# A change to a kernel

A Trainium2 kernel in raw Bass. Each change is traced through the code before it is run; then its result is given, and at the end why.

## The inputs

From the reference program:

~~~python
D_MODEL = 1024
BATCH = 1
SEQ = 1024
DEPTH = 1
BRANCH_WIDTH = D_MODEL // 2
HEAD_DIM = 64
N_BRANCH = 4
CONV_WIDTH_A = BRANCH_WIDTH
CONV_K = 3
NSA_HEADS = BRANCH_WIDTH // HEAD_DIM
NSA_KV_GROUPS = 2
NSA_REP = NSA_HEADS // NSA_KV_GROUPS
NSA_WIDTH = NSA_HEADS * HEAD_DIM
KV_WIDTH = NSA_KV_GROUPS * HEAD_DIM
CMP_BLOCK = 32
CMP_STRIDE = 16
SLC_BLOCK = 64
SLC_TOPN = 16
WIN = 512
Q_BLOCK = 128
NEG = -1e30
FORCE = 1e6
POOL_WINDOWS = (2, 4, 8, 16)
POOL_GROUPS = len(POOL_WINDOWS)
POOL_GROUP_DIM = BRANCH_WIDTH // POOL_GROUPS
POOL_WIDTH = BRANCH_WIDTH
SGU_CHUNK = 128
SGU_GROUPS = 4
SGU_WIDTH = BRANCH_WIDTH
SGU_GROUP_DIM = SGU_WIDTH // SGU_GROUPS
D_FF = 2816
FF_CONV_K = 3
RMS_EPS = 1e-6
IN_SPLITS = (CONV_WIDTH_A, CONV_WIDTH_A, CONV_WIDTH_A, NSA_WIDTH, 6 * KV_WIDTH, 3 * NSA_HEADS,
             POOL_WIDTH, 2 * SGU_WIDTH, N_BRANCH * D_MODEL)
N_IN = sum(IN_SPLITS)
kernel_name = 'hybrid_gated_parallel_mixer'
_drawn_inputs = setup_inputs
def setup_inputs(seed: int = 0) -> dict:
    key = jax.random.key(seed)
    k = jax.random.split(key, 20)
    f32 = jnp.float32
    nrm = lambda kk, shape: jax.random.normal(kk, shape, f32)
    L = DEPTH
    return {
        'x': nrm(k[0], (BATCH, SEQ, D_MODEL)),
        'norm1_g': 1.0 + 0.1 * nrm(k[1], (L, D_MODEL)),
        'w_in': nrm(k[2], (L, D_MODEL, N_IN)) * D_MODEL ** -0.5,
        'conv_a_w': nrm(k[3], (L, CONV_K, CONV_WIDTH_A)) * CONV_K ** -0.5,
        'qk_norm_g': 1.0 + 0.1 * nrm(k[4], (L, 4, HEAD_DIM)),
        'cmp_pe': 0.5 * nrm(k[5], (L, 2, CMP_BLOCK, HEAD_DIM)),
        'cmp_w1': nrm(k[6], (L, 2, CMP_BLOCK * HEAD_DIM, HEAD_DIM)) * (CMP_BLOCK * HEAD_DIM) ** -0.5,
        'cmp_w2': nrm(k[7], (L, 2, HEAD_DIM, HEAD_DIM)) * HEAD_DIM ** -0.5,
        'pool_w': nrm(k[8], (L, POOL_GROUPS, POOL_GROUP_DIM, POOL_GROUP_DIM)) * POOL_GROUP_DIM ** -0.5,
        'pool_scale': 1.0 + 0.1 * nrm(k[9], (L, POOL_WIDTH)),
        'sgu_norm_g': 1.0 + 0.1 * nrm(k[10], (L, SGU_WIDTH)),
        'sgu_w': nrm(k[11], (L, SGU_GROUPS, SGU_CHUNK, SGU_CHUNK)) * SGU_CHUNK ** -0.5,
        'sgu_b': 1.0 + 0.1 * nrm(k[12], (L, SGU_GROUPS, SGU_CHUNK)),
        'w_branch': nrm(k[13], (L, N_BRANCH, BRANCH_WIDTH, D_MODEL)) * BRANCH_WIDTH ** -0.5,
        'w_o': nrm(k[14], (L, D_MODEL, D_MODEL)) * D_MODEL ** -0.5,
        'norm2_g': 1.0 + 0.1 * nrm(k[15], (L, D_MODEL)),
        'w_up': nrm(k[16], (L, D_MODEL, 2 * D_FF)) * D_MODEL ** -0.5,
        'conv_ff_w': nrm(k[17], (L, FF_CONV_K, D_FF)) * FF_CONV_K ** -0.5,
        'w_down': nrm(k[18], (L, D_FF, D_MODEL)) * D_FF ** -0.5,
    }
def setup_inputs(seed=0):
    import zlib
    import numpy as np
    out = dict(_drawn_inputs(seed))
    spreads = {}
    factors = {'qk_norm_g': 8.0, 'sgu_norm_g': 2.76}
    for name, (base, spread) in spreads.items():
        noise = np.random.default_rng([zlib.crc32(name.encode()), seed]).standard_normal(out[name].shape)
        drawn = base * np.exp(spread * noise) if base else spread * noise
        out[name] = __import__('jax').numpy.asarray(drawn.astype(out[name].dtype))
    for name, factor in factors.items():
        out[name] = (out[name] * factor).astype(out[name].dtype)
    return out
~~~

## The kernel

This version passes the check below. Parts that the changes do not touch are left out, as marked.

~~~python
from contextlib import ExitStack
import numpy as np
import concourse.bass as bass
from concourse import mybir
ALU = mybir.AluOpType
ACT = mybir.ActivationFunctionType
F32 = mybir.dt.float32
F32R = mybir.dt.float32r
BF16 = mybir.dt.bfloat16
AX = mybir.AxisListType.X
P = 128
S = 1024
DM = 1024
BW = 512
# ... lines 15 to 17 left out
CMP_STRIDE = 16
CMP_BLOCK = 32
WIN = 512
D_FF = 2816
# ... lines 22 to 24 left out
TT = S // P
KT = DM // P
BK = BW // P
FT = D_FF // P
HALF = 512
NCMP = (S - CMP_BLOCK) // CMP_STRIDE + 1
CW = NCMP + 1
L16 = CMP_BLOCK // 2
KV = GROUPS * HD
COL_Q = 3 * BW
COL_KV = COL_Q + BW
# ... lines 36 to 46 left out
CHAIN_TURN = 8 * TT + 11 + 2 * 3 * TT + 1
C_CA = 0
# ... lines 49 to 56 stand in the diff
    def enter(self, i, per_turn):
        self.base, self.at, self.per_turn = i * per_turn, self.n, per_turn
    def leave(self, turns):
        assert self.n - self.at == self.per_turn, (self.n - self.at, self.per_turn)
        self.n, self.base = self.at + turns * self.per_turn, 0
# ... lines 62 to 64 left out
    def wait(self):
        self.eng.wait_ge(self.sem, self.base + self.n)
    def link(self, ins):
# ... lines 68 to 74 stand in the diff
    if n > 0:
        eng.wait_ge(semaphore, base + n)
TILE_ORDER = list(range(TT - 1, -1, -1))
COMPRESS = (3, 6, 10)
def attention_tasks():
    tasks = []
    for i in TILE_ORDER:
        first = max(0, i - WIN // P)
# ... lines 83 to 103 left out
    slots, at = [], 0
    for u in range(len(units) + LAG + 4):
        slot = dict(n=u, pieces=[], unit=None, values=None, turn=None, sum=None, final=None, evacuate=None)
# ... lines 107 to 115 left out
        for n, last in enumerate(last_unit):
# ... lines 117 to 127 left out
def build(nc, x, norm1_g, w_in, conv_a_w, qk_norm_g, cmp_pe, cmp_w1, cmp_w2, pool_w, pool_scale,
# ... lines 129 to 133 left out
    for slot in slots:
# ... lines 135 to 139 left out
    with ExitStack() as ctx:
        def place(name, at_kb, shape, dt):
            return nc.alloc_sbuf_tensor_at(name, shape, dt, offset=SBUF_BASE + int(at_kb * KB))
        def sem(name):
            return ctx.enter_context(nc.semaphore(name))
        actT_h = place("actT_h", 0, [P, KT, S], F32R)
        actT_l = place("actT_l", 32, [P, KT, S], F32R)
# ... lines 147 to 151 left out
        raw = place("raw", 96, [P, 2, 1024], F32)
# ... lines 153 to 199 left out
        sgu_g = place("sgu_g", 160, [P, BW], F32)
        sgu_bias = place("sgu_bias", 162, [P, BK, P], F32)
        sgu_w32 = place("sgu_w32", 164, [P, BK, P], F32)
# ... lines 203 to 208 left out
        wo_h = place("wo_h", 160, [P, KT, DM], F32R)
        wo_l0 = place("wo_l0", 192, [P, 2, DM], F32R)
        wo_l2 = place("wo_l2", 64, [P, KT - 2, DM], F32R)
        x2a = place("x2a", 202.5, [P, 4, TT], F32)
# ... lines 213 to 225 stand in the diff
            t = place(name, cur[0], shape, dt)
# ... lines 227 to 235 left out
        chan = small("chan", [P, CHAN])
# ... lines 237 to 258 left out
        bank = ctx.enter_context(nc.psum_tensor("bank", [P, 8, HALF], F32))
        flat = bank[:, :, :].rearrange("p b n -> p (b n)")
# ... lines 261 to 271 left out
        xT_done = sem("xT_done")
        norm_loaded = sem("norm_loaded")
        xh_done = sem("xh_done")
        xl_done = sem("xl_done")
# ... lines 276 to 316 left out
        pl_done = sem("pl_done")
        mm_done = sem("mm_done")
        freed = sem("freed")
# ... lines 320 to 323 left out
        obl_done = sem("obl_done")
# ... lines 325 to 335 left out
        sguc_loaded = sem("sguc_loaded")
# ... lines 337 to 349 left out
        mgh_done = sem("mgh_done")
# ... lines 351 to 364 stand in the diff
        passed = sem("passed")
# ... lines 366 to 381 left out
        def turned_tile(first_bank, t):
# ... lines 383 to 388 stand in the diff
            sp.dma_start(x_in[:, 0, :], x[0, 0:P, :]).then_inc(x_loaded[0], 16)
            sp.dma_start(norm1_b[:, :], norm1_g[0].partition_broadcast(P)).then_inc(norm_loaded, 16)
            for t in range(1, TT):
                sp.dma_start(x_in[:, t, :], x[0, t * P:(t + 1) * P, :]).then_inc(x_loaded[t], 16)
            for at, src, n in ((C_CA, conv_a_w[0].rearrange("j c -> (j c)"), 3 * BK),
                               (C_CF, conv_ff_w[0].rearrange("j c -> (j c)"), 3 * FT), (C_PS, pool_scale[0], BK)):
                sp.dma_start(chan_rows[at:at + n, :], src.rearrange("(k p) -> k p", p=P)).then_inc(const_loaded, 16)
# ... lines 396 to 401 left out
            for g in range(GROUPS):
# ... lines 403 to 405 left out
                for c in SPLIT_ORDER:
# ... lines 407 to 409 left out
                    elif c < 6:
                        if g and c == 2:
                            sp.wait_ge(qkT_done, g * TT)
                        for k in range(2):
                            kt = 2 * (c - 2) + k
                            cols = w_in[0, kt * P:(kt + 1) * P, COL_KV:COL_KV + 6 * KV].rearrange("p (j n) -> p j n", n=KV)
# ... lines 416 to 428 left out
            def load(m, slot, dst, src):
                sp.wait_ge(pl_done, m + 1)
                sp.sem_inc(passed, 1)
                sp.dma_start(dst, src).then_inc(piece_loaded[slot], 16)
            def ring_piece(slot, k=KT):
                return raw[:, slot, 0:k * P].rearrange("p (k n) -> p k n", k=k)
# ... lines 435 to 441 left out
            def sp_value(v):
                return v if isinstance(v, int) else sp.snap(v)
            with sp.Fori(0, KT // 2) as t:
                load_merge(1, t, PIECE["merge1"])
            for c in range(3 * BK):
                col = (BW, 2 * BW, 0)[c % 3] + (c // 3) * P
# ... lines 448 to 453 left out
            for c in range(BK):
                if c == 1:
                    sp.wait_ge(v_mm, TT)
                    sp.dma_start(pool_w32[:, :, :], pool_w[0].rearrange("g c d -> c g d")).then_inc(poolw_loaded, 16)
# ... lines 458 to 463 stand in the diff
                load_merge(3, t, PIECE["merge3"])
            for c in range(KT):
                load(PIECE["wo"] + c, c % 2, raw[:, c % 2, :], w_o[0, c * P:(c + 1) * P, :])
            sp.wait_ge(mgl_done, 1)
            sp.dma_start(norm2_b[:, :], norm2_g[0].partition_broadcast(P)).then_inc(norm_loaded, 16)
# ... lines 469 to 486 stand in the diff
        def _(pool):
# ... lines 488 to 494 left out
            nc.gpsimd.affine_select(out=ident[:, :], in_=ident[:, :], compare_op=ALU.not_equal, fill=1.0,
                                    base=0, pattern=[[-1, P]], channel_multiplier=1).then_inc(consts_made, 1)
            nc.gpsimd.affine_select(out=tri[:, :], in_=tri[:, :], compare_op=ALU.is_ge, fill=NEG,
                                    base=0, pattern=[[-1, P]], channel_multiplier=1).then_inc(consts_made, 1)
            nc.gpsimd.affine_select(out=wstart[:, :], in_=wstart[:, :], compare_op=ALU.is_gt, fill=NEG,
                                    base=0, pattern=[[1, P]], channel_multiplier=-1).then_inc(consts_made, 1)
            nc.gpsimd.affine_select(out=cmask[:, :, :], in_=cmask[:, :, :], compare_op=ALU.is_ge, fill=NEG,
                                    base=1 - CMP_BLOCK, pattern=[[P, TT], [-CMP_STRIDE, CW]],
                                    channel_multiplier=1).then_inc(consts_made, 1)
            nc.gpsimd.affine_select(out=any31[:, :], in_=any31[:, :], compare_op=ALU.is_ge, fill=0.0,
                                    base=1 - CMP_BLOCK, pattern=[[0, 1]], channel_multiplier=1).then_inc(consts_made, 1)
            pool.wait_ge(consts_made, 11)
            nc.gpsimd.tensor_copy(identb[:, :], ident[:, :]).then_inc(consts_made, 1)
            with pool.Fori(0, GROUPS) as g:
# ... lines 509 to 516 left out
                for slot in slots:
# ... lines 518 to 528 left out
                    if slot["sum"] is not None:
# ... lines 530 to 532 left out
                        nc.gpsimd.tensor_tensor(o[0], o[0], o[1], ALU.add).then_inc(pool_chain, 1)
                        pool.wait_ge(pool_chain, g * TT + i + 1)
                        nc.gpsimd.tensor_tensor(o[0], o[0], o[2], ALU.add).then_inc(summed, 1)
                pool.wait_ge(ol_done, g * TT + TT)
# ... lines 537 to 550 stand in the diff
                act.wait_ge(x_loaded[t], 16)
                if t:
# ... lines 553 to 650 left out
            def high_ring(turn, per, m, c, slot):
                act.wait_ge(piece_loaded[slot], turn * (per // 2 * 16) + (m // 2 * 16 + 16))
                act.wait_ge(mm_done, turn * per + (c + 1))
                nc.scalar.activation(ring_h[:, slot, :], raw[:, slot, :], ACT.Copy).then_inc(ph_done, 1)
# ... lines 655 to 742 left out
            with act.Fori(0, KT // 2 - 1) as t:
                merge(3, t, PIECE["merge3"], CHUNK["merge3"], 3 * KT)
            merge(3, KT // 2 - 1, PIECE["merge3"], CHUNK["merge3"], 3 * KT, last=True)
            act.wait_ge(mm_done, 2 + CHUNK["ff"] - 1)
            for k in range(KT):
# ... lines 748 to 754 stand in the diff
                    act.wait_ge(sq_done, TT + t)
                nc.scalar.activation(squares2[:, :], x2[:, t, :], ACT.Square, accum_out=ssq[:, t:t + 1]).then_inc(sq_done, 1)
            def root(t0, t1, count):
                act.wait_ge(xa_done, TT + count)
                nc.scalar.activation(x2a[:, 1, t0:t1], x2a[:, 0, t0:t1], ACT.Sqrt).then_inc(xr_done, 1)
# ... lines 760 to 762 left out
            for t in range(TT):
                if t < 4:
                    sum_of_squares(4 + t)
                act.wait_ge(xT_done, TT + t + 1)
# ... lines 767 to 794 stand in the diff
            def inverse_root(a, root, y, t, n, root_done, count):
                dve.wait_ge(root_done, count)
                ch.link(nc.vector.reciprocal(y, root))
                ch.link(nc.vector.tensor_tensor(t, y, y, ALU.mult))
                ch.link(nc.vector.tensor_tensor(t, t, a, ALU.mult))
                ch.link(nc.vector.tensor_scalar(t, t, -0.5, 1.5, ALU.mult, ALU.add))
# ... lines 801 to 807 stand in the diff
            ch.link(nc.vector.tensor_copy(vc_h[:, 0:HD], zc[0:CW, 0:HD]))
            ch.link(nc.vector.tensor_copy(vc_l[:, :], zc[0:CW, 0:HD + 1]))
            ch.link(nc.vector.tensor_scalar(vc_h[:, HD:HD + 1], zc[0:CW, 0:1], 1.0, None, ALU.add))
# ... lines 811 to 960 left out
            def low_ring(turn, m, slot):
                low(turn, 4, m, ring_l[:, slot, :], raw[:, slot, :], ring_h[:, slot, :])
# ... lines 963 to 981 left out
            def own(semaphore, value):
                dve.wait_ge(semaphore, value)
# ... lines 984 to 1104 left out
            def merged_low(k):
                own(acc_done, 2 + 3 * KT + k + 1)
                dve.wait_ge(mgh_done, k + 1)
                nc.vector.tensor_tensor(actT_l[:, k, :], merged[:, k, :], actT_h[:, k, :].bitcast(F32),
                        ALU.subtract).then_inc(mgl_done, 1)
                low(0, 4, PIECE["wo"] + k, wo_low(k), raw[:, k % 2, :], wo_h[:, k, :])
            def first_merged():
                merged_low(0)
                merged_low(1)
# ... lines 1114 to 1120 stand in the diff
                nc.vector.scalar_tensor_tensor(xn2[:, t % 2, :], x2[:, t, :], x2a[:, 2, t:t + 1], norm2_b[:, :],
                                               ALU.mult, ALU.mult).then_inc(xn_done, 1)
            def residual(t):
                dve.wait_ge(x_loaded[t], 32)
                dve.wait_ge(wo_mm, t + 1)
                b = 2 * (t % 4) if t < 4 else 2 * (t % 2)
                nc.vector.tensor_tensor(x2[:, t, :], x2[:, t, :], flat[:, b * HALF:(b + 2) * HALF],
                        ALU.add).then_inc(x2_done, 1)
# ... lines 1129 to 1140 left out
            for t in range(TT):
# ... lines 1142 to 1144 left out
                cols = slice(t * P, (t + 1) * P)
                nc.vector.tensor_tensor(actT_l[:, :, cols], turned_tile(4, t), actT_h[:, :, cols].bitcast(F32),
                                        ALU.subtract).then_inc(xl_done, 1)
                if t + 2 < TT:
# ... lines 1149 to 1198 stand in the diff
            for t in range(TT):
# ... lines 1200 to 1378 left out
            def chunk(turn, m, c, slot, k_tiles, ah, al, tile, normed_tiles=False):
                pe.wait_ge(pl_done, turn * 4 + (2 + m + 1))
                pe.wait_ge(freed, turn * 4 + (c + 1))
                product(k_tiles, lambda k: ring_h[:, slot, k * P:(k + 1) * P], lambda k: ring_l[:, slot, k * P:(k + 1) * P],
                        ah, al, 2 * tile, normed_tiles).then_inc(mm_done, 1)
# ... lines 1384 to 1474 left out
            def turn_normed(t):
                pe.wait_ge(xn_done, TT + t + 1)
                if t < 2:
                    pe.wait_ge(x2_done, t + 3)
                else:
                    pe.wait_ge(xl_done, TT + t - 1)
                for k in range(KT):
                    ins = nc.tensor.transpose(bank[:, 4 + 2 * (t % 2) + k // 4, (k % 4) * P:(k % 4 + 1) * P],
                                              xn2[:, t % 2, k * P:(k + 1) * P], ident[:, :])
                ins.then_inc(xT_done, 1)
            for t in range(TT - 3):
                if t < 4:
                    pe.wait_ge(x2_done, t + 1 if t < 2 else t + 3)
# ... lines 1488 to 1528 stand in the diff
        arrays[f"in_{name}"] = a
        args.append(nc.dram_tensor(f"in_{name}", a.shape, mybir.dt.from_np(a.dtype), kind="ExternalInput").ap())
    args.append(nc.dram_tensor("out_0", (1, S, DM), F32, kind="ExternalOutput").ap())
    build(nc, *args)
    return run(nc, [arrays], core_ids=[0]).results[0]["out_0"]
~~~

## The check

Each version is built for the chip and then run in the instruction-level simulator with its race detector on. The run must end, and the outputs must be finite and agree with the reference within bounds. A version can fail by a data race, a semaphore race, a deadlock, NaN or inf, wrong values, a read of memory that it has not written, or a refusal by the build. The simulator fills memory that was never written with NaN and refuses most reads of bytes that still belong to an earlier tile.

## Change 1, to the kernel above

~~~diff
--- before.py
+++ after.py
@@ -49,8 +49,13 @@
 C_CF = C_CA + 3 * BK
 C_PS = C_CF + 3 * FT
 CHAN = C_PS + BK
+DMA_SCRATCH = 2048
 SBUF_BASE = 16512
+SBUF_LOW = (DMA_SCRATCH - 16384) / 1024
 KB = 1024
+DIRECT = 2
+SEVENS = FT - DIRECT
+NB = 4
 class Chain:
     def __init__(self, eng, sem):
         self.eng, self.sem, self.n, self.base, self.at = eng, sem, 0, 0, 0
@@ -68,7 +73,7 @@
         self.mark(ins)
         self.wait()
 STAGES = (("merge1", 16, 16), ("conv", 12, 12), ("merge0", 16, 16), ("v", 4, 0), ("pool", 4, 4), ("merge2", 16, 16),
-          ("u", 4, 4), ("merge3", 16, 16), ("wo", 8, 0), ("ff", 2 * FT, 2 * FT))
+          ("u", 4, 4), ("merge3", 16, 16), ("wo", 8, 0), ("ff", 0, 0))
 PIECE = {name: sum(n for _, n, _ in STAGES[:i]) for i, (name, _, _) in enumerate(STAGES)}
 CHUNK = {name: sum(n for _, _, n in STAGES[:i]) for i, (name, _, _) in enumerate(STAGES)}
 def after(eng, semaphore, base, n):
@@ -213,13 +218,20 @@
         xn2 = place("xn2", 88, [P, 2, DM], F32)
         norm2_b = place("norm2_b", 152, [P, DM], F32)
         squares2 = place("squares2", 156, [P, DM], F32)
-        wd_raw = place("wd_raw", 64, [P, 2, DM], F32)
-        wd_h = place("wd_h", 72, [P, 2, DM], F32R)
-        wd_l = place("wd_l", 80, [P, 2, DM], F32R)
-        ffc = place("ffc", 88, [P, 2, S], F32)
-        ffa_h = place("ffa_h", 152, [P, 2, S], F32R)
-        ffa_l = place("ffa_l", 160, [P, 2, S], F32R)
-        ffg = place("ffg", 168, [P, 2, S + 2], F32)
+        block_h = place("block_h", 104, [P, NB, HALF], F32R)
+        block_l = place("block_l", 112, [P, NB, HALF], F32R)
+        ffc = place("ffc", 64, [P, S], F32)
+        ffa_h = place("ffa_h", 68, [P, S], F32R)
+        ffa_l = place("ffa_l", 72, [P, S], F32R)
+        wd_raw = place("wd_raw", 84, [P, DM], F32)
+        wd_h = place("wd_h", 88, [P, DM], F32R)
+        wd_l = place("wd_l", 92, [P, DM], F32R)
+        ffd = place("ffd", 200, [P, HALF], F32)
+        side = [place(f"side{i}", -6 + 2 * i, [P, HALF], F32) for i in range(3)]
+        t1_h, t1_l, t2_h, t2_l, t3_h, t3_l, t4_h, t4_l = (
+            place(name, at, [P, 4, HALF], F32R) for name, at in (
+                ("t1_h", SBUF_LOW), ("t1_l", 76), ("t2_h", 152), ("t2_l", 160), ("t3_h", 168), ("t3_l", 176),
+                ("t4_h", 184), ("t4_l", 192)))
         cur = [202.75]
         def small(name, shape, dt=F32):
             n = int(np.prod(shape[1:])) * (2 if dt == BF16 else 4)
@@ -351,14 +363,29 @@
         mgl_done = sem("mgl_done")
         wo_mm = sem("wo_mm")
         x2_done = sem("x2_done")
-        gcopy_done = sem("gcopy_done")
-        ffc_done = sem("ffc_done")
+        fw_loaded = sem("fw_loaded")
+        side_done = sem("side_done")
+        fh_done = sem("fh_done")
+        fl_done = sem("fl_done")
+        f_mm = sem("f_mm")
+        fhalf_mm = sem("fhalf_mm")
+        seed_done = sem("seed_done")
+        fe_done = sem("fe_done")
+        upper_done = sem("upper_done")
+        other_done = sem("other_done")
+        tap_done = sem("tap_done")
+        conv_done = sem("conv_done")
         silu_done = sem("silu_done")
+        gated_up = sem("gated_up")
         ffh_done = sem("ffh_done")
         ffl_done = sem("ffl_done")
-        wd_loaded = [sem("wd_loaded0"), sem("wd_loaded1")]
+        wd_loaded = sem("wd_loaded")
         wdh_done = sem("wdh_done")
         wdl_done = sem("wdl_done")
+        whole_done = sem("whole_done")
+        tdiff_done = sem("tdiff_done")
+        th_done = sem("th_done")
+        tl_done = sem("tl_done")
         d_mm = sem("d_mm")
         d_done = sem("d_done")
         out_done = sem("out_done")
@@ -383,6 +410,18 @@
             b = first_bank + 2 * (t % 2)
             return bank[:, b:b + 2, :].rearrange("p b (k n) -> p (b k) n", n=P)
         MIXED = ((), (0, 1, 2, 3), (4, 5, 6, 7), ())
+        raw_block = [raw[:, i // 2, i % 2 * HALF:(i % 2 + 1) * HALF] for i in range(4)]
+        operand_of = (side[0][:, :], raw_block[0], side[2][:, :], raw_block[1], side[1][:, :], raw_block[3], side[2][:, :])
+        side_of = {0: 1, 2: 3, 4: 2, 6: 4}
+        def corner(a, k0, half):
+            return a[:, k0:k0 + 4, half * HALF:(half + 1) * HALF]
+        b11, b12, b21, b22 = ((corner(actT_h, 4 * i, j), corner(actT_l, 4 * i, j)) for i in range(2) for j in range(2))
+        t1, t2, t3, t4 = ((h[:, :, :], l[:, :, :]) for h, l in ((t1_h, t1_l), (t2_h, t2_l), (t3_h, t3_l), (t4_h, t4_l)))
+        def first_op(u):
+            return u * 4 if isinstance(u, int) and u <= DIRECT else u * 7 - DIRECT * 3
+        def tap(u, j):
+            at = u + (C_CF + j * FT)
+            return chan[:, at:at + 1] if isinstance(u, int) else chan[:, bass.ds(at, 1)]
         block = ctx.enter_context(nc.Block())
         @block.sync
         def _(sp):
@@ -458,6 +497,11 @@
                 load(PIECE["pool"] + c, c % 2, ring_piece(c % 2), w_in_k[:, :, COL_POOL + c * P:COL_POOL + (c + 1) * P])
             with sp.Fori(0, KT // 2) as t:
                 load_merge(2, t, PIECE["merge2"])
+            sp.wait_ge(obl_done, 2 * BK)
+            sp.dma_start(sgu_g[:, :], sgu_norm_g[0].partition_broadcast(P)).then_inc(sguc_loaded, 16)
+            sp.dma_start(sgu_bias[:, :, :].rearrange("p g t -> p (g t)"),
+                         sgu_b[0].rearrange("g t -> (g t)").partition_broadcast(P)).then_inc(sguc_loaded, 16)
+            sp.dma_start(sgu_w32[:, :, :], sgu_w[0].rearrange("g t s -> t g s")).then_inc(sguc_loaded, 16)
             for c in range(BK):
                 load(PIECE["u"] + c, c % 2, ring_piece(c % 2), w_in_k[:, :, COL_SGU + c * P:COL_SGU + (c + 1) * P])
             with sp.Fori(0, KT // 2) as t:
@@ -469,18 +513,35 @@
             for t in range(TT):
                 sp.wait_ge(mgl_done, t + 1)
                 sp.dma_start(x2[:, t, :], x[0, t * P:(t + 1) * P, :]).then_inc(x_loaded[t], 16)
-            with sp.Fori(0, FT // 2) as t:
-                cols = [sp.snap((t * 2 + a) * P + up * D_FF) for a in range(2) for up in range(2)]
-                rows = [sp.snap(t * (2 * P * DM) + a * P * DM) for a in range(2)]
-                for c in range(4):
-                    load(t * 4 + (PIECE["ff"] + c), c % 2, ring_piece(c % 2),
-                         w_up[0].rearrange("(k p) n -> p k n", p=P)[:, :, bass.ds(cols[c], P)])
-                for a in range(2):
-                    sp.wait_ge(wdl_done, t * 2 + (a + 1))
-                    sp.dma_start(wd_raw[:, a, :], w_down[0].rearrange("r n -> (r n)")[bass.ds(rows[a],
-                            P * DM)].rearrange("(p n) -> p n", p=P)).then_inc(wd_loaded[a], 16)
+            w_up_k = w_up[0].rearrange("(k p) n -> p k n", p=P)
+            w_down_flat = w_down[0].rearrange("r n -> (r n)")
+            def up_columns(u):
+                for i, col in enumerate((u * P, u * P + D_FF)):
+                    at = bass.ds(sp_value(col), P)
+                    sp.dma_start(ring_piece(i), w_up_k[:, :, at]).then_inc(fw_loaded, 16)
+            def down_rows(u):
+                at = bass.ds(sp_value(u * (P * DM)), P * DM)
+                sp.dma_start(wd_raw[:, :], w_down_flat[at].rearrange("(p n) -> p n", p=P)).then_inc(wd_loaded, 16)
+            sp.wait_ge(pl_done, 2 + PIECE["ff"])
+            up_columns(0)
+            sp.wait_ge(wo_mm, TT)
+            down_rows(0)
+            sp.wait_ge(fl_done, 4)
+            up_columns(1)
+            sp.wait_ge(wdl_done, 1)
+            down_rows(1)
+            sp.wait_ge(fl_done, 8)
+            up_columns(2)
+            with sp.Fori(0, SEVENS - 1) as t:
+                sp.wait_ge(wdl_done, t + DIRECT)
+                down_rows(t + DIRECT)
+                sp.wait_ge(fl_done, t * 7 + (4 * DIRECT + 6))
+                sp.wait_ge(side_done, t * 4 + 4)
+                up_columns(t + (DIRECT + 1))
+            sp.wait_ge(wdl_done, FT - 1)
+            down_rows(FT - 1)
             for t in range(TT):
-                sp.wait_ge(d_done, 2 + (FT // 2 - 1) * TT + t + 1)
+                sp.wait_ge(d_done, 2 + (FT - 1) * TT + t + 1)
                 sp.dma_start(out[0, t * P:(t + 1) * P, :], x2[:, t, :]).then_inc(out_done, 16)
             sp.wait_ge(out_done, 16 * TT)
         @block.gpsimd
@@ -537,14 +598,45 @@
             pool.wait_ge(v_mm, TT)
             nc.gpsimd.iota(pool_t16[:, :], pattern=[[1, 16]], base=1, channel_multiplier=0,
                            allow_small_or_imprecise_dtypes=True).then_inc(iota_done, 1)
-            pool.wait_ge(obl_done, 2 * BK)
-            pool.dma_start(sgu_g[:, :], sgu_norm_g[0].partition_broadcast(P)).then_inc(sguc_loaded, 16)
-            pool.dma_start(sgu_bias[:, :, :].rearrange("p g t -> p (g t)"),
-                           sgu_b[0].rearrange("g t -> (g t)").partition_broadcast(P)).then_inc(sguc_loaded, 16)
-            pool.dma_start(sgu_w32[:, :, :], sgu_w[0].rearrange("g t s -> t g s")).then_inc(sguc_loaded, 16)
             pool.wait_ge(sguc_loaded, 48)
             nc.gpsimd.affine_select(out=sgu_w32[:, :, :], in_=sgu_w32[:, :, :], compare_op=ALU.is_ge, fill=0.0,
                                     base=0, pattern=[[0, BK], [-1, P]], channel_multiplier=1).then_inc(sguw_masked, 1)
+            def whole(out_, b, k):
+                return nc.gpsimd.tensor_tensor(out_, b[0][:, k, :].bitcast(F32), b[1][:, k, :].bitcast(F32), ALU.add)
+            def minus(out_, a, b):
+                return nc.gpsimd.tensor_tensor(out_, a, b, ALU.subtract)
+            s0, s1, s2 = (x[:, :] for x in side)
+            pool.wait_ge(xl_done, 2 * TT)
+            for k in range(4):
+                pool.wait_ge(whole_done, 2 * k + 2)
+                minus(s0, s1, s0).then_inc(tdiff_done, 1)
+                if k:
+                    pool.wait_ge(tl_done, 4 * k - 1)
+                    pool.wait_ge(tdiff_done, 6 * k)
+                whole(s2, b22, k).then_inc(tdiff_done, 1)
+                pool.wait_ge(tdiff_done, 6 * k + 2)
+                minus(s1, s2, s1).then_inc(tdiff_done, 1)
+                pool.wait_ge(tdiff_done, 6 * k + 3)
+                minus(s2, s2, s0).then_inc(tdiff_done, 1)
+                pool.wait_ge(tl_done, 4 * k + 2)
+                whole(s1, b21, k).then_inc(tdiff_done, 1)
+                pool.wait_ge(tdiff_done, 6 * k + 5)
+                minus(s1, s1, s2).then_inc(tdiff_done, 1)
+            pool.wait_ge(tl_done, 16)
+            pool.wait_ge(tdiff_done, 24)
+            with pool.Fori(0, SEVENS) as t:
+                base = t * 7 + 4 * DIRECT
+                pool.wait_ge(fw_loaded, t * 32 + 32 * (DIRECT + 1))
+                pool.wait_ge(fl_done, base - 6)
+                minus(s0, raw_block[0], raw_block[2]).then_inc(side_done, 1)
+                pool.wait_ge(fl_done, base - 2)
+                nc.gpsimd.tensor_tensor(s1, raw_block[2], raw_block[3], ALU.add).then_inc(side_done, 1)
+                pool.wait_ge(fl_done, base)
+                pool.wait_ge(side_done, t * 4 + 2)
+                minus(s2, s1, raw_block[0]).then_inc(side_done, 1)
+                pool.wait_ge(fl_done, base + 3)
+                pool.wait_ge(side_done, t * 4 + 3)
+                minus(s2, raw_block[1], s2).then_inc(side_done, 1)
         @block.scalar
         def _(act):
             def input_squares(t):
@@ -748,7 +840,25 @@
                 act.wait_ge(acc_done, 2 + 3 * KT + k + 1)
                 nc.scalar.activation(actT_h[:, k, :], merged[:, k, :], ACT.Copy).then_inc(mgh_done, 1)
                 high(PIECE["wo"] + k, k % 2, wo_h[:, k, :], raw[:, k % 2, :])
-            high_ring(0, 4, PIECE["ff"], CHUNK["ff"], 0)
+            def high_block(u, o):
+                n = first_op(u) + o
+                sevens = not (isinstance(u, int) and u < DIRECT)
+                if sevens and o in side_of:
+                    act.wait_ge(side_done, (u - DIRECT) * 4 + side_of[o])
+                else:
+                    act.wait_ge(fw_loaded, u * 32 + 32)
+                if isinstance(u, int) and u == 0:
+                    act.wait_ge(mm_done, 2 + CHUNK["ff"])
+                elif o >= 4:
+                    act.wait_ge(f_mm, n - 3)
+                elif isinstance(u, int) and u <= DIRECT:
+                    act.wait_ge(f_mm, n - 3)
+                else:
+                    act.wait_ge(f_mm, n - (3 if o == 3 else 2) + (0 if o < 3 else -3))
+                src = operand_of[o] if sevens else raw_block[o]
+                nc.scalar.activation(block_h[:, o % 4, :], src, ACT.Copy).then_inc(fh_done, 1)
+            for o in range(4):
+                high_block(0, o)
             def sum_of_squares(t):
                 act.wait_ge(x2_done, t + 1)
                 if t:
@@ -767,28 +877,95 @@
                 nc.scalar.activation(actT_h[:, :, t * P:(t + 1) * P], turned_tile(4, t), ACT.Copy).then_inc(xh_done, 1)
                 if t < 4:
                     root(4 + t, 5 + t, 2 + t)
-            def ff(turn, last=False):
-                m0, c0 = PIECE["ff"], CHUNK["ff"]
-                for a in range(2):
-                    high_ring(turn, 4, m0 + 2 * a + 1, c0 + 2 * a + 1, 1)
-                    act.wait_ge(mm_done, turn * 4 + (2 + c0 + 2 * a + 1))
-                    nc.scalar.activation(ffg[:, a, 2:], flat[:, 0:1024], ACT.Copy).then_inc(gcopy_done, 1)
-                    if a == 1:
-                        for k in range(2):
-                            act.wait_ge(wd_loaded[k], turn * 16 + 16)
-                            if not (isinstance(turn, int) and turn == 0):
-                                act.wait_ge(d_mm, turn * TT)
-                            nc.scalar.activation(wd_h[:, k, :], wd_raw[:, k, :], ACT.Copy).then_inc(wdh_done, 1)
-                    if not (last and a == 1):
-                        high_ring(turn, 4, m0 + 2 * a + 2, c0 + 2 * a + 2, 0)
-                    act.wait_ge(ffc_done, turn * 2 + (a + 1))
-                    nc.scalar.activation(ffc[:, a, :], ffc[:, a, :], ACT.Silu).then_inc(silu_done, 1)
-                    act.wait_ge(freed, turn * 4 + (4 + c0 + 2 * a + 2))
-                    nc.scalar.activation(ffa_h[:, a, :], ffc[:, a, :], ACT.Copy).then_inc(ffh_done, 1)
-            ff(0)
-            with act.Fori(1, FT // 2 - 1) as t:
-                ff(t)
-            ff(FT // 2 - 1, last=True)
+            def first_tap(u, half, ready):
+                act.wait_ge(*ready)
+                if not (isinstance(u, int) and u == 0):
+                    act.wait_ge(ffl_done, u * 2 + (half - 1))
+                nc.scalar.activation(ffc[:, half * HALF:(half + 1) * HALF], bank[:, half, :], ACT.Copy,
+                                     scale=tap(u, 2)).then_inc(tap_done, 1)
+            def silu(u, half):
+                act.wait_ge(conv_done, u * 4 + (2 * half + 2))
+                o_ = ffc[:, half * HALF:(half + 1) * HALF]
+                nc.scalar.activation(o_, o_, ACT.Silu).then_inc(silu_done, 1)
+            def high_ff(u, half):
+                act.wait_ge(gated_up, u * 2 + (half + 1))
+                if not (isinstance(u, int) and u == 0):
+                    act.wait_ge(d_mm, u * TT + (4 * half + 4 - TT))
+                cols = slice(half * HALF, (half + 1) * HALF)
+                nc.scalar.activation(ffa_h[:, cols], ffc[:, cols], ACT.Copy).then_inc(ffh_done, 1)
+            def high_down(u):
+                act.wait_ge(wd_loaded, u * 16 + 16)
+                if not (isinstance(u, int) and u == 0):
+                    act.wait_ge(d_mm, u * TT)
+                else:
+                    act.wait_ge(xT_done, 2 * TT)
+                nc.scalar.activation(wd_h[:, :], wd_raw[:, :], ACT.Copy).then_inc(wdh_done, 1)
+            def last_bank(u, done):
+                act.wait_ge(f_mm, done)
+                if not (isinstance(u, int) and u == 0):
+                    act.wait_ge(gated_up, u * 2)
+                nc.scalar.activation(ffd[:, :], bank[:, 3, :], ACT.Copy).then_inc(fe_done, 1)
+            def high_t(k):
+                for i, (at, t_, s_) in enumerate(((1, t1, 0), (3, t3, 1), (4, t2, 2), (6, t4, 1))):
+                    act.wait_ge(tdiff_done, 6 * k + at)
+                    nc.scalar.activation(t_[0][:, k, :], side[s_][:, :], ACT.Copy).then_inc(th_done, 1)
+            first_tap(0, 0, (fhalf_mm, 1))
+            silu(0, 0)
+            high_t(0)
+            high_ff(0, 0)
+            high_block(1, 0)
+            first_tap(0, 1, (f_mm, 2))
+            silu(0, 1)
+            high_block(1, 1)
+            high_block(1, 2)
+            last_bank(0, 4)
+            high_block(1, 3)
+            high_ff(0, 1)
+            high_down(0)
+            high_t(1)
+            first_tap(1, 0, (fhalf_mm, 3))
+            silu(1, 0)
+            high_t(2)
+            high_ff(1, 0)
+            first_tap(1, 1, (f_mm, 6))
+            silu(1, 1)
+            high_t(3)
+            high_block(2, 0)
+            high_block(2, 1)
+            last_bank(1, 8)
+            high_ff(1, 1)
+            high_down(1)
+            def seven(u, last=False):
+                n = first_op(u)
+                high_block(u, 2)
+                if not (isinstance(u, int) and u == DIRECT):
+                    first_tap(u - 1, 1, (f_mm, n))
+                high_block(u, 3)
+                if not (isinstance(u, int) and u == DIRECT):
+                    silu(u - 1, 1)
+                high_block(u, 4)
+                if not (isinstance(u, int) and u == DIRECT):
+                    high_ff(u - 1, 1)
+                last_bank(u, n + 1)
+                act.wait_ge(f_mm, n + 2)
+                act.wait_ge(conv_done, u * 4)
+                nc.scalar.activation(bank[:, 1, :], bank[:, 0, :], ACT.Copy).then_inc(seed_done, 1)
+                high_block(u, 5)
+                high_block(u, 6)
+                first_tap(u, 0, (f_mm, n + 4))
+                silu(u, 0)
+                if not last:
+                    high_block(u + 1, 0)
+                    high_block(u + 1, 1)
+                high_ff(u, 0)
+                high_down(u)
+            seven(DIRECT)
+            with act.Fori(DIRECT + 1, FT - 1) as u:
+                seven(u)
+            seven(FT - 1, last=True)
+            first_tap(FT - 1, 1, (f_mm, first_op(FT)))
+            silu(FT - 1, 1)
+            high_ff(FT - 1, 1)
         @block.vector
         def _(dve):
             ch = Chain(dve, dve_chain)
@@ -801,7 +978,6 @@
                 ch.link(nc.vector.tensor_tensor(y, y, t, ALU.mult))
             dve.sem_inc(freed, 4)
             dve.sem_inc(pl_done, 2)
-            dve.sem_inc(wdl_done, 2)
             dve.sem_inc(acc_done, 2)
             dve.sem_inc(d_done, 2)
             dve.wait_ge(consts_made, 6)
@@ -1114,7 +1290,15 @@
             merge(3, KT // 2 - 1, PIECE["merge3"], CHUNK["merge3"], 3 * KT, last=True, beside=first_merged, beside_at=1)
             for k in range(2, KT):
                 merged_low(k)
-            low_ring(0, PIECE["ff"], 0)
+            def low_block(u, o):
+                n = first_op(u) + o
+                sevens = not (isinstance(u, int) and u < DIRECT)
+                dve.wait_ge(fh_done, n + 1)
+                src = operand_of[o] if sevens else raw_block[o]
+                nc.vector.tensor_tensor(block_l[:, o % 4, :], src, block_h[:, o % 4, :].bitcast(F32),
+                                        ALU.subtract).then_inc(fl_done, 1)
+            for o in range(4):
+                low_block(0, o)
             def normed(t):
                 if t >= 2:
                     dve.wait_ge(xT_done, TT + t - 1)
@@ -1149,50 +1333,125 @@
                     normed(t + 2)
                 if t < 4:
                     second_norm(4 + t, 5 + t, 2 + t)
-            ch.link(nc.vector.memset(ffg[:, :, 0:2], 0.0))
-            def add_down(turn, tiles=range(TT)):
+            def other_taps(u, half):
+                dve.wait_ge(tap_done, u * 2 + (half + 1))
+                at = half * HALF
+                for i, back in enumerate((1, 2)):
+                    lo = at if half else back
+                    if i:
+                        dve.wait_ge(conv_done, u * 4 + (2 * half + 1))
+                    nc.vector.scalar_tensor_tensor(ffc[:, lo:at + HALF], flat[:, lo - back:at + HALF - back], tap(u, 2 - back),
+                                                   ffc[:, lo:at + HALF], ALU.mult, ALU.add).then_inc(conv_done, 1)
+            def times_up(u, half, ready):
+                dve.wait_ge(silu_done, u * 2 + (half + 1))
+                dve.wait_ge(*ready)
+                o_ = ffc[:, half * HALF:(half + 1) * HALF]
+                nc.vector.tensor_tensor(o_, o_, ffd[:, :] if half else bank[:, 2, :], ALU.mult).then_inc(gated_up, 1)
+            def low_ff(u, half):
+                dve.wait_ge(ffh_done, u * 2 + (half + 1))
+                cols = slice(half * HALF, (half + 1) * HALF)
+                nc.vector.tensor_tensor(ffa_l[:, cols], ffc[:, cols], ffa_h[:, cols].bitcast(F32),
+                                        ALU.subtract).then_inc(ffl_done, 1)
+            def low_down(u):
+                dve.wait_ge(wdh_done, u + 1)
+                nc.vector.tensor_tensor(wd_l[:, :], wd_raw[:, :], wd_h[:, :].bitcast(F32), ALU.subtract).then_inc(wdl_done, 1)
+            def add_down(u, *tiles):
                 for t in tiles:
-                    dve.wait_ge(d_mm, (turn - 1) * TT + (t + 1))
+                    dve.wait_ge(d_mm, u * TT + (t + 1))
                     nc.vector.tensor_tensor(x2[:, t, :], x2[:, t, :], flat[:, (2 + t % 2) * 1024:(3 + t % 2) * 1024],
                                             ALU.add).then_inc(d_done, 1)
-            def ff(turn, last=False):
-                m0, c0 = PIECE["ff"], CHUNK["ff"]
-                for a in range(2):
-                    low_ring(turn, m0 + 2 * a + 1, 1)
-                    dve.wait_ge(gcopy_done, turn * 2 + (a + 1))
-                    dve.sem_inc(freed, 1)
-                    g_, o_ = ffg[:, a, :], ffc[:, a, :]
-                    taps = [chan[:, bass.ds(turn * 2 + (C_CF + j * FT + a), 1)] for j in range(3)]
-                    if not (isinstance(turn, int) and turn == 0):
-                        own(ffl_done, (turn - 1) * 2 + (a + 1))
-                    ch.link(nc.vector.tensor_scalar(o_, g_[:, 0:S], taps[0], None, ALU.mult))
-                    ch.link(nc.vector.scalar_tensor_tensor(o_, g_[:, 1:S + 1], taps[1], o_, ALU.mult, ALU.add))
-                    down_before = a == 0 and not (isinstance(turn, int) and turn == 0)
-                    if down_before:
-                        add_down(turn, range(1))
-                    nc.vector.scalar_tensor_tensor(o_, g_[:, 2:S + 2], taps[2], o_, ALU.mult, ALU.add).then_inc(ffc_done, 1)
-                    if down_before:
-                        add_down(turn, range(1, TT))
-                    if a == 1:
-                        for k in range(2):
-                            dve.wait_ge(wdh_done, turn * 2 + (k + 1))
-                            nc.vector.tensor_tensor(wd_l[:, k, :], wd_raw[:, k, :], wd_h[:, k, :].bitcast(F32),
-                                                    ALU.subtract).then_inc(wdl_done, 1)
-                    if not (last and a == 1):
-                        low_ring(turn, m0 + 2 * a + 2, 0)
-                    dve.wait_ge(silu_done, turn * 2 + (a + 1))
-                    dve.wait_ge(mm_done, turn * 4 + (2 + c0 + 2 * a + 2))
-                    nc.vector.tensor_tensor(o_, o_, flat[:, 1024:2048], ALU.mult).then_inc(freed, 1)
-                    dve.wait_ge(ffh_done, turn * 2 + (a + 1))
-                    nc.vector.tensor_tensor(ffa_l[:, a, :], o_, ffa_h[:, a, :].bitcast(F32),
-                            ALU.subtract).then_inc(ffl_done, 1)
-            ff(0)
-            with dve.Fori(1, FT // 2 - 1) as t:
-                ch.enter(t - 1, 4)
-                ff(t)
-                ch.leave(FT // 2 - 2)
-            ff(FT // 2 - 1, last=True)
-            add_down(FT // 2)
+            def whole(k):
+                if k:
+                    dve.wait_ge(tdiff_done, 6 * k)
+                for b, s_ in ((b11, side[0]), (b12, side[1])):
+                    nc.vector.tensor_tensor(s_[:, :], b[0][:, k, :].bitcast(F32), b[1][:, k, :].bitcast(F32),
+                                            ALU.add).then_inc(whole_done, 1)
+            def low_t(k):
+                for i, (t_, s_) in enumerate(((t1, 0), (t3, 1), (t2, 2), (t4, 1))):
+                    dve.wait_ge(th_done, 4 * k + i + 1)
+                    nc.vector.tensor_tensor(t_[1][:, k, :], side[s_][:, :], t_[0][:, k, :].bitcast(F32),
+                                            ALU.subtract).then_inc(tl_done, 1)
+            own(xl_done, 2 * TT)
+            whole(0)
+            other_taps(0, 0)
+            low_t(0)
+            times_up(0, 0, (fhalf_mm, 2))
+            low_ff(0, 0)
+            own(tl_done, 4)
+            whole(1)
+            low_block(1, 0)
+            other_taps(0, 1)
+            low_block(1, 1)
+            low_block(1, 2)
+            times_up(0, 1, (fe_done, 1))
+            low_block(1, 3)
+            low_ff(0, 1)
+            low_down(0)
+            low_t(1)
+            own(tl_done, 8)
+            whole(2)
+            other_taps(1, 0)
+            add_down(0, 0, 1)
+            low_t(2)
+            own(tl_done, 12)
+            whole(3)
+            times_up(1, 0, (fhalf_mm, 4))
+            add_down(0, 2, 3)
+            low_ff(1, 0)
+            other_taps(1, 1)
+            add_down(0, 4)
+            low_t(3)
+            low_block(2, 0)
+            low_block(2, 1)
+            add_down(0, 5)
+            times_up(1, 1, (fe_done, 2))
+            add_down(0, 6, 7)
+            low_ff(1, 1)
+            low_down(1)
+            def seven(u, last=False):
+                n = first_op(u)
+                first = isinstance(u, int) and u == DIRECT
+                low_block(u, 2)
+                if not first:
+                    other_taps(u - 1, 1)
+                low_block(u, 3)
+                if not first:
+                    times_up(u - 1, 1, (other_done, u - DIRECT))
+                low_block(u, 4)
+                if not first:
+                    low_ff(u - 1, 1)
+                low_block(u, 5)
+                add_down(u - 1, 0)
+                dve.wait_ge(f_mm, n + 3)
+                dve.wait_ge(fe_done, u + 1)
+                nc.vector.tensor_tensor(bank[:, 2, :], ffd[:, :], bank[:, 1, :], ALU.add).then_inc(upper_done, 1)
+                low_block(u, 6)
+                add_down(u - 1, 1, 2, 3)
+                other_taps(u, 0)
+                add_down(u - 1, 4)
+                dve.wait_ge(f_mm, n + 5)
+                nc.vector.tensor_tensor(ffd[:, :], ffd[:, :], bank[:, 1, :], ALU.add).then_inc(other_done, 1)
+                if not last:
+                    low_block(u + 1, 0)
+                add_down(u - 1, 5)
+                times_up(u, 0, (f_mm, n + 6))
+                if not last:
+                    low_block(u + 1, 1)
+                add_down(u - 1, 6)
+                low_ff(u, 0)
+                add_down(u - 1, 7)
+                low_down(u)
+            seven(DIRECT)
+            with dve.Fori(DIRECT + 1, FT - 1) as u:
+                seven(u)
+            seven(FT - 1, last=True)
+            add_down(FT - 1, 0)
+            other_taps(FT - 1, 1)
+            add_down(FT - 1, 1)
+            times_up(FT - 1, 1, (other_done, SEVENS))
+            add_down(FT - 1, 2)
+            low_ff(FT - 1, 1)
+            add_down(FT - 1, 3, 4, 5, 6, 7)
         @block.tensor
         def _(pe):
             pe.wait_ge(consts_made, 12)
@@ -1488,41 +1747,97 @@
                     for k in range(KT):
                         output_products(4 + t, k, 2 * (t % 2))
                 turn_normed(t)
-            def down(turn):
-                pe.wait_ge(ffl_done, turn * 2)
-                pe.wait_ge(wdl_done, turn * 2 + 2)
-                for t in range(TT):
-                    pe.wait_ge(d_done, (turn - 1) * TT + (t + 1))
+            def down(u, *tiles):
+                for t in tiles:
+                    if t == 0:
+                        pe.wait_ge(wdl_done, u + 1)
+                    if t % 4 == 0:
+                        pe.wait_ge(ffl_done, u * 2 + (t // 4 + 1))
+                    if not (isinstance(u, int) and u == 0 and t < 2):
+                        pe.wait_ge(d_done, u * TT + (t + 1))
                     o = [bank[:, 4 + 2 * (t % 2) + h, :] for h in range(2)]
-                    for k in range(2):
-                        ah, al = (a[:, k, t * P:(t + 1) * P] for a in (ffa_h, ffa_l))
-                        for n, (av, w) in enumerate(((ah, wd_h), (ah, wd_l), (al, wd_h))):
-                            for h in range(2):
-                                ins = nc.tensor.matmul(o[h], av, w[:, k, h * HALF:(h + 1) * HALF],
-                                                       start=k == 0 and n == 0, stop=k == 1 and n == 2)
+                    ah, al = (a[:, t * P:(t + 1) * P] for a in (ffa_h, ffa_l))
+                    for n, (av, w) in enumerate(((ah, wd_h), (ah, wd_l), (al, wd_h))):
+                        for h in range(2):
+                            ins = nc.tensor.matmul(o[h], av, w[:, h * HALF:(h + 1) * HALF], start=n == 0, stop=n == 2)
                     ins.then_inc(d_mm, 1)
-            def ff(turn):
-                m0, c0 = PIECE["ff"], CHUNK["ff"]
-                for c in range(4):
-                    if not (isinstance(turn, int) and turn == 0 and c < 2):
-                        pe.wait_ge(freed, turn * 4 + (4 + c0 + c - 1))
-                    at_start = isinstance(turn, int) and turn == 0 and c == 0
-                    if at_start:
-                        pe.wait_ge(x2_done, TT - 1)
-                    chunk(turn, m0 + c, c0 + c, c % 2, KT, actT_h, actT_l, c % 2, normed_tiles=at_start)
-                    if c == 0 and not (isinstance(turn, int) and turn == 0):
-                        down(turn)
-            ff(0)
-            with pe.Fori(1, FT // 2 - 1) as t:
-                ff(t)
-            ff(FT // 2 - 1)
-            down(FT // 2)
+            def block_product(out_bank, slot, b, start, stop, seeded=False):
+                o = bank[:, out_bank, :]
+                for k in range(4):
+                    wh, wl = (a[:, slot, k * P:(k + 1) * P] for a in (block_h, block_l))
+                    nc.tensor.matmul(o, wh, b[0][:, k, :], start=start and k == 0, stop=False, skip_group_check=seeded)
+                    nc.tensor.matmul(o, wh, b[1][:, k, :], start=False, stop=False, skip_group_check=seeded)
+                    ins = nc.tensor.matmul(o, wl, b[0][:, k, :], start=False, stop=stop and k == 3, skip_group_check=seeded)
+                return ins
+            def direct(u, beside=()):
+                beside = iter(beside)
+                for half, row in ((0, (b11, b21)), (1, (b12, b22))):
+                    if u == 0:
+                        pe.wait_ge(xl_done, TT + 4 * (half + 1))
+                        pe.wait_ge(x2_done, TT - 1 + half)
+                    else:
+                        pe.wait_ge(conv_done, (u - 1) * 4 + 4)
+                    for o in range(4):
+                        if half == 0:
+                            pe.wait_ge(fl_done, u * 4 + o + 1)
+                        if o == 2:
+                            if u == 0:
+                                pe.wait_ge(x2_done, TT)
+                            elif half == 0:
+                                pe.wait_ge(gated_up, (u - 1) * 2 + 1)
+                            else:
+                                pe.wait_ge(fe_done, u)
+                        ins = block_product((half, half, 2 + half, 2 + half)[o], o, row[o % 2], o % 2 == 0, o % 2 == 1)
+                        if half:
+                            ins.then_inc(f_mm, 1)
+                        elif o % 2:
+                            ins.then_inc(fhalf_mm, 1)
+                        if u == 0 and half == 0 and o < 3:
+                            turn_normed(TT - 3 + o)
+                        for t in next(beside, ()):
+                            down(u - 1, t)
+            direct(0)
+            direct(1, ((), (0,), (1,), (2,), (3,), (4,), (5,), (6, 7)))
+            pe.wait_ge(tl_done, 16)
+            def seven(u):
+                n = first_op(u)
+                def operand(o):
+                    pe.wait_ge(fl_done, n + (o + 1))
+                operand(0)
+                pe.wait_ge(fe_done, u)
+                block_product(3, 0, t3, True, True).then_inc(f_mm, 1)
+                operand(1)
+                pe.wait_ge(conv_done, u * 4)
+                block_product(0, 1, b11, True, True).then_inc(f_mm, 1)
+                down(u - 1, 0)
+                operand(2)
+                pe.wait_ge(seed_done, (u - DIRECT) + 1)
+                block_product(1, 2, t2, False, True, seeded=True).then_inc(f_mm, 1)
+                down(u - 1, 1, 2)
+                operand(3)
+                block_product(0, 3, b21, False, True, seeded=True).then_inc(f_mm, 1)
+                down(u - 1, 3, 4)
+                operand(4)
+                pe.wait_ge(upper_done, (u - DIRECT) + 1)
+                block_product(1, 0, t1, False, True, seeded=True).then_inc(f_mm, 1)
+                down(u - 1, 5)
+                operand(5)
+                block_product(2, 1, t4, False, True, seeded=True).then_inc(f_mm, 1)
+                down(u - 1, 6, 7)
+                operand(6)
+                pe.wait_ge(other_done, (u - DIRECT) + 1)
+                block_product(1, 2, b22, False, True, seeded=True).then_inc(f_mm, 1)
+            seven(DIRECT)
+            with pe.Fori(DIRECT + 1, FT - 1) as u:
+                seven(u)
+            seven(FT - 1)
+            down(FT - 1, *range(TT))
 _INS = ["x", "norm1_g", "w_in", "conv_a_w", "qk_norm_g", "cmp_pe", "cmp_w1", "cmp_w2", "pool_w", "pool_scale",
         "sgu_norm_g", "sgu_w", "sgu_b", "w_branch", "w_o", "norm2_g", "w_up", "conv_ff_w", "w_down"]
 def kernel(**inputs):
     import concourse.bacc as bacc
     from concourse.bass_utils import run_bass_kernel_spmd as run
-    nc = bacc.Bacc("TRN2", target_bir_lowering=False, num_devices=1)
+    nc = bacc.Bacc("TRN2", target_bir_lowering=False, num_devices=1, dynamic_dma_scratch_size=DMA_SCRATCH)
     arrays, args = {}, []
     for name in _INS:
         a = np.ascontiguousarray(inputs[name])
~~~

### Trace

1. Hunks, in order.
- Constants: `DMA_SCRATCH` 2048, `SBUF_LOW` −14 KiB, `DIRECT` 2, `SEVENS` 20; stage "ff" becomes (0, 0).
- Placement: `block_h/l` 104/112, `ffc` 64, `ffa_h/l` 68/72, `wd_raw/h/l` 84/88/92, `ffd` 200, `side` −6 to 0, eight 8 KiB T tiles.
- New semaphores and helpers (`raw_block`, `operand_of`, `b11..b22`, `tap`).
- SP: takes the three sgu DMAs; new `up_columns`, `down_rows`.
- Pool: forms T tiles and weight sums.
- ACT, DVE, PE: two direct units, then twenty seven-product units on banks 0-3, down-projection on banks 4-7.
- `Bacc` gets the smaller scratch.

2. Is the algebra right? A11..A22 are `raw_block[0..3]` (gate k 0-3, gate k 4-7, up k 0-3, up k 4-7). Pool gives T1=B12−B11, T3=B22−B12, T2=B22−T1, `t4`=B21−T2, and s0=A11−A21, s1=A21+A22=S1, s2=S1−A11=S2, then A12−S2=S4. P7=s0·T3 goes to `ffd`. Bank 0 = P1, copied to bank 1; bank 1 += S2·T2 gives U2. Bank 0 += A12·B21 gives C11. Bank 2 = P7+U2, += A22·(B21−T2) gives C21. Bank 1 += S1·T1 gives U4; `ffd` += U4 gives C22; bank 1 += S4·B22 gives C12. These are Winograd's identities. The taps match the removed code: `tap(u, 2)` on column t, `tap(u, 2 - back)` on t−back.

3. Do seeded matmuls add or overwrite? The Trainium skill, "PSUM — Partial Sum Buffer", warns that ScalarE and VectorE writes leave the written-bits alone, so a seed is added to only where the bit is set. `direct(1)` writes all 512 columns and 128 partitions of banks 1 and 2, and `seven` never uses `start=True` on them again. Bank 0 is restarted by op 1 and fully rewritten. The bits are set at every seeded product.

4. Overlays. `t1_h` starts at 16512−14336=2176, above the 2048 scratch, and ends at 10368 where `side0` begins; `side2` ends at 16512. `wd_raw` lies in `wo_l2` (64-88): closed by `sp.wait_ge(wo_mm, TT)`. `wd_h/l` cover `xn2`: closed by `act.wait_ge(xT_done, 2 * TT)`. The T tiles cover `norm2_b`, `squares2`, `wo_h`, `wo_l0`, `wo_l2`; all their writes follow `xl_done` 16, which follows the last transpose, and the Trainium skill, "TensorE: Matmul & The Clock Gate", states matmuls end in program order. `ffc` is first written after `fhalf_mm` 1, likewise behind the wo matmuls. `ffd` spans 200-202, below `x2a`. The places of `ring_h`, `ring_l`, `x2` are left out; `mm_done` 2+CHUNK["ff"] is the count after the last chunk (the removed code expected 2+c0+1 after one more).

5. T stage, k=1. Pool waits `whole_done` 4; s2 is rewritten after `tl_done` 3 (low of t2) and `tdiff_done` 6; s1 is rewritten with b21 after `tl_done` 6 (low of t3). Each Pool read of a Pool result has a `tdiff_done` wait (8, 9, 11). DVE `whole(1)` follows `tl_done` 4 and `tdiff_done` 6. ACT reads at 7, 9, 10, 12. The interleave resolves: `tdiff_done` 12 needs `tl_done` 6, which needs only `th_done` 6.

6. Block slots. With n=`first_op(u)` (0, 4, 8, 15, …, 141; 148 at the end): u=1, o=0 waits `f_mm` 1, the second-half use of slot 0. For u=3: o=0 waits 13 (op 4 of u=2, index 12), o=1 14, o=2 15, o=3 12 (index 11), o=4 16 (index 15). Every wait names the slot's last reader. Side tiles for u=3: s0 after `fl_done` 9, s1 after 13, s2 after 15 and again after 18; these are ops 0, 4, 6 of u=2 and op 2 of u=3. `raw` is reloaded after `fl_done` n+6 and `side_done` 4(t+1), so no reader remains.

7. Can `fw_loaded` be met early? Two DMAs share it and all waits are on 32(u+1). The next pair is issued only after `fl_done` and `side_done` counts that follow those waits. `down_rows(u)` waits `wdl_done` u, so one `wd_loaded` DMA is in flight; rows 0, 1, 2..20, 21 are all loaded. The dropped `sem_inc(wdl_done, 2)` agrees with `wdl_done` u+1 in `down`.

8. PSUM banks. At u=0, bank 0 waits `x2_done` 7 (tile 6) and banks 1-3 wait 8 (tile 7). Bank 0: `other_taps(u-1, 1)` reads its tail, and both op 1 and the seed copy wait `conv_done` 4u; op 3 follows `seed_done`. Bank 1: op 2 after the seed, DVE read after `f_mm` n+3, op 4 after `upper_done`, DVE read after n+5, op 6 after `other_done`, ACT read after n+7. Bank 2: the DVE write follows `times_up(u-1, 0)` through `gated_up` and `ffh_done`. Bank 3: `fe_done` u. `ffd` is refilled after `gated_up` 2u. Each DVE op has one PSUM input, Pool touches none, and PSUM writes are fp32.

9. Down path. For g=8u+t, PE waits `d_done` g+1 = 2+(g−2)+1, the add of the tile two back on the same banks. `high_ff(u, 0)` waits `d_mm` 8u−4, `high_ff(u, 1)` and `high_down(u)` wait 8u. `first_tap` waits `ffl_done` 2u−1 or 2u, the last reader of that half of `ffc`. The stores wait 171..178, the final counts.

10. Is there a cycle? In `direct(1)`, `down(0, 2)` needs `add_down(0, 0)`, which sits behind `other_taps(1, 0)`, needing `fhalf_mm` 3, already given. In `seven(u)`, op 1 needs `conv_done` 4u, reached from `f_mm` n. `down(u-1, 3)` needs add 1, behind `low_block(u, 6)`, which needs `f_mm` n+3. `low_block(u+1, 0)` needs the reload (`fl_done` n+6, `wdl_done` u, both earlier on DVE) and `f_mm` n+5. Tiles 6 and 7 need adds 4 and 5, both ahead of `times_up(u, 0)`'s wait. In the tail `down(21, 4)` needs `ffl_done` 44, issued after add 2. Every wait is reachable.

11. Moved sgu DMAs. They keep the `obl_done` wait and now come after the merge2 loads. The DVE and PE waits on `sguc_loaded` and `sguw_masked` are left out. The Trainium skill does not say how the builder treats a per-partition `scale` on Copy, `skip_group_check` or the scratch argument; the semaphore total cannot be formed.

12. Weighing. No printed line gives a fault that is certain or even possible. The riskiest new access is the ScalarE seed of bank 1 followed by matmuls without start; it is closed by `act.wait_ge(conv_done, u * 4)`, `pe.wait_ge(seed_done, ...)` and the bits left by `direct(1)`. What remains open is a build refusal or a cycle through the unprinted sgu waits. The version is expected to pass.

Verdict before the run: it passes the check (chance of passing: 66 in 100).

### Result

The version passed the check. It also gave the right result on a Trainium2 chip.

## Why change 1 passed

A near version deadlocked:

~~~text
DeadlockException: Deadlock detected!
simulate(): machine quiescent with 54 timeline(s) still parked — deadlock:
  core 0 I-11033: parked on SemWait { wait: SyncWait { sync_type: semaphore, id: 231, ant_name: Some("d_done"), wait_mode: sem_ge_imm, wait_value: Some(6), wait_reg: None }, receive_overhead_ns: 29 }
  core 0 I-11050: 
~~~

From that version to this one:

~~~diff
--- before.py
+++ after.py
@@ -927,10 +927,10 @@
             silu(1, 0)
             high_t(2)
-            high_block(2, 0)
             high_ff(1, 0)
             first_tap(1, 1, (f_mm, 6))
             silu(1, 1)
+            high_t(3)
+            high_block(2, 0)
             high_block(2, 1)
-            high_t(3)
             last_bank(1, 8)
             high_ff(1, 1)
@@ -1397,12 +1397,11 @@
             whole(3)
             times_up(1, 0, (fhalf_mm, 4))
-            add_down(0, 2)
-            low_block(2, 0)
-            add_down(0, 3)
+            add_down(0, 2, 3)
             low_ff(1, 0)
             other_taps(1, 1)
-            low_block(2, 1)
             add_down(0, 4)
             low_t(3)
+            low_block(2, 0)
+            low_block(2, 1)
             add_down(0, 5)
             times_up(1, 1, (fe_done, 2))
~~~

The tightest place is the hand-over from `direct(1)` to `seven(DIRECT)`, where waits sit in ACT, DVE and PE queues that run in written order. The deciding rule comes from the code: no wait may stand ahead of work that its own increment needs.

In the near version `low_block(2, 0)` stood between `add_down(0, 2)` and `add_down(0, 3)` on DVE. It waits `fh_done` 9 from `high_block(2, 0)`, which waits `f_mm` n−3 = 5 and `side_done` 1. Pool gives `side_done` 1 only after `pool.wait_ge(tl_done, 16)`. That count comes from `low_t(3)`, which stood later in the same DVE queue, and its feeder `high_t(3)` stood behind the blocked `high_block(2, 0)` on ACT. The cycle is certain. Only three adds ran, so `d_done` stopped at 2+3 = 5. The message parks a wait on `d_done` 6, the value `down(0, 5)` asks for (0·8+5+1), so it is likely PE, a victim of the cycle.

The passing order puts `high_t(3)` before `high_block(2, 0)` and `low_t(3)` before `low_block(2, 0)`. Then `tl_done` 16 is reached with no wait on `side_done`. The chip run also gave the right result.

The trace in hindsight. The forecast was right, but the trace missed the tightest place. Step 10 declared "Every wait is reachable" after testing `down(0, 2)`, the steady `seven(u)` and the tail. It never followed `high_block(2, 0)` → `side_done` 1 → `tl_done` 16 → `low_t(3)`, the chain that the near version broke. Steps 3, 6, 8 and 9 closed the seed, slot and bank risks. Step 4 rested on the left-out places of `ring_h`, `ring_l`, `x2`; step 11 on the left-out sgu waits. The result settles those, the per-partition `scale` on Copy, `skip_group_check` and the 2048-byte scratch.

To carry over. When a one-time setup stage is interleaved by hand with the first operands of a loop on in-order queues, follow each loop operand's wait back through its producer to that producer's entry waits (here `tl_done` 16). Check that the instructions giving those counts stand earlier in every queue that holds the wait.
